# A change to a kernel

A Trainium2 kernel in Tile. Each change is traced through the code before it is run; then its result is given, and at the end why.

## The inputs

From the reference program:

~~~python
D_MODEL = 1024
BATCH = 1
SEQ = 256
DEPTH = 2
CHUNK = 64
D_MIX = D_MODEL
CONV_GROUPS = 8
CONV_GROUP_DIM = 64
W_CONV = CONV_GROUPS * CONV_GROUP_DIM
CONV_K = 3
LRU_HEADS = 8
LRU_HEAD_DIM = 64
W_LRU = LRU_HEADS * LRU_HEAD_DIM
LRU_CONV_K = 4
RG_C = 8.0
D_IN_TOT = 3 * W_CONV + 2 * W_LRU
D_FF = 3584
N_EXPERTS = 8
TOP_K = 2
N_DENSE = (DEPTH + 1) // 2
N_MOE = DEPTH // 2
EPS = 1e-6
kernel_name = "hybrid_shortconv_rglru_moe_trunk"
_drawn_inputs = setup_inputs
def setup_inputs(seed: int = 0) -> dict:
    key = jax.random.key(seed)
    ks = jax.random.split(key, 24)
    f32 = jnp.float32
    nrm = lambda k, shape, fan_in: jax.random.normal(k, shape, f32) * (fan_in ** -0.5)
    u = jax.random.uniform(ks[11], (DEPTH, W_LRU), f32, minval=0.9, maxval=0.999)
    a0 = u ** (1.0 / RG_C)
    lam = jnp.log(a0) - jnp.log1p(-a0)
    return {
        "x": jax.random.normal(ks[0], (BATCH, SEQ, D_MODEL), f32),
        "norm_mix": 1.0 + 0.02 * jax.random.normal(ks[1], (DEPTH, D_MODEL), f32),
        "norm_ffn": 1.0 + 0.02 * jax.random.normal(ks[2], (DEPTH, D_MODEL), f32),
        "norm_final": 1.0 + 0.02 * jax.random.normal(ks[3], (D_MODEL,), f32),
        "w_in": nrm(ks[4], (DEPTH, D_MODEL, D_IN_TOT), D_MODEL),
        "conv_w": nrm(ks[5], (DEPTH, CONV_K, W_CONV), CONV_K),
        "lru_conv_w": nrm(ks[6], (DEPTH, LRU_CONV_K, W_LRU), LRU_CONV_K),
        "lru_conv_b": 0.02 * jax.random.normal(ks[7], (DEPTH, W_LRU), f32),
        "lru_wa": nrm(ks[8], (DEPTH, LRU_HEADS, LRU_HEAD_DIM, LRU_HEAD_DIM), LRU_HEAD_DIM),
        "lru_ba": 0.02 * jax.random.normal(ks[9], (DEPTH, W_LRU), f32),
        "lru_wx": nrm(ks[10], (DEPTH, LRU_HEADS, LRU_HEAD_DIM, LRU_HEAD_DIM), LRU_HEAD_DIM),
        "lru_bx": 0.02 * jax.random.normal(ks[12], (DEPTH, W_LRU), f32),
        "lru_lambda": lam,
        "w_out": nrm(ks[13], (DEPTH, D_MIX, D_MODEL), D_MIX),
        "ffn_w_gate": nrm(ks[14], (N_DENSE, D_MODEL, D_FF), D_MODEL),
        "ffn_w_up": nrm(ks[15], (N_DENSE, D_MODEL, D_FF), D_MODEL),
        "ffn_w_down": nrm(ks[16], (N_DENSE, D_FF, D_MODEL), D_FF),
        "w_router": nrm(ks[17], (N_MOE, D_MODEL, N_EXPERTS), D_MODEL),
        "moe_w_gate": nrm(ks[18], (N_MOE, N_EXPERTS, D_MODEL, D_FF), D_MODEL),
        "moe_w_up": nrm(ks[19], (N_MOE, N_EXPERTS, D_MODEL, D_FF), D_MODEL),
        "moe_w_down": nrm(ks[20], (N_MOE, N_EXPERTS, D_FF, D_MODEL), D_FF),
    }
def setup_inputs(seed=0):
    import zlib
    import numpy as np
    out = dict(_drawn_inputs(seed))
    spreads = {}
    factors = {'norm_final': 8.996, 'lru_ba': 26.99, 'lru_bx': 8.0}
    for name, (base, spread) in spreads.items():
        noise = np.random.default_rng([zlib.crc32(name.encode()), seed]).standard_normal(out[name].shape)
        drawn = base * np.exp(spread * noise) if base else spread * noise
        out[name] = __import__('jax').numpy.asarray(drawn.astype(out[name].dtype))
    for name, factor in factors.items():
        out[name] = (out[name] * factor).astype(out[name].dtype)
    return out
~~~

## The kernel

This version passes the check below. Parts that the changes do not touch are left out, as marked.

~~~python
from contextlib import ExitStack
import concourse.bass as bass
import concourse.tile as tile
from concourse import mybir
from concourse._compat import with_exitstack
F32 = mybir.dt.float32
F16 = mybir.dt.float16
I32 = mybir.dt.int32
AF = mybir.ActivationFunctionType
OP = mybir.AluOpType
PSUM = bass.MemoryType.PSUM
P = 128
T = 256
D = 1024
KD = D // P
NE = 8
NG = 14
CAP = 80
EPS = 1e-6
SX = 16.0
SY = 4.0
SW = 256.0
IN_SCALE = 1.0 / (SX * SW)
OUT_SCALE = 1.0 / (SY * SW)
RAW = 11
SPLIT = 9
MOE = 28 + 3 * NG
SPARE = (("gw", "ig"), ("a", "th"), ("cs", "r"))
LEAD = (7.0, 3.0)
FIRST_SPARE = MOE + 9 + RAW
_SMALL = {}
_n = 0
for _name, _w in (("nm", 16), ("nf", 16), ("nl", 8), ("cw", 24), ("lw", 32), ("lb", 8), ("ba", 8),
                  ("bx", 8), ("lam", 8), ("wr", 64)):
    _SMALL[_name] = (_n, _n + _w)
    _n += _w
NSMALL = _n
NORMS = 40
@with_exitstack
def trunk(ctx: ExitStack, tc: tile.TileContext, x, w, small, gates, last, out):
    nc = tc.nc
    V, S, PE, G = nc.vector, nc.scalar, nc.tensor, nc.gpsimd
    const = ctx.enter_context(tc.tile_pool(name="const", bufs=1))
    rawp = ctx.enter_context(tc.tile_pool(name="rawp", bufs=RAW))
    spl = ctx.enter_context(tc.tile_pool(name="spl", bufs=SPLIT))
    wk = ctx.enter_context(tc.tile_pool(name="wk", bufs=1))
    pp = ctx.enter_context(tc.tile_pool(name="pp", bufs=4, space=PSUM))
    def t4(n, shape=(P, 4, T), dt=F32, **kw):
        return wk.tile(list(shape), dt, name=n, tag=n, **kw)
    def mm(shape=(P, 2, T), dt=F32):
        return pp.tile(list(shape), dt, name="mm", tag="mm", bufs=4)
    def acc(shape=(P, 2, T), dt=F32):
        return pp.tile(list(shape), dt, name="acc", tag="acc", bufs=4)
    xT = t4("xT", (P, KD, T))
    for k in range(0, KD, 2):
        nc.sync.dma_start(xT[:, k:k + 2], x[:, k:k + 2])
    sm = const.tile([P, NSMALL], F32, name="sm")
    nc.sync.dma_start(sm[:, :NORMS], small[:, :NORMS])
    par = {n: sm[:, a:b] for n, (a, b) in _SMALL.items()}
    raw, parts = {}, {}
    state = {"loaded": 0, "split": 0, "experts": False}
    NT = w.shape[0]
    def load(upto):
        while state["loaded"] < min(upto, NT, NT if state["experts"] else FIRST_SPARE):
            i = state["loaded"]
            at = i - FIRST_SPARE
            if 0 <= at < len(SPARE):
                raw[i] = [(slice(j * 1024, (j + 1) * 1024), t4(n, (P, 1024))) for j, n in enumerate(SPARE[at])]
            else:
                t = rawp.tile([P, 2048], F32, name="raw")
                raw[i] = [(sl, t[:, sl]) for sl in pieces(i)]
            for sl, t in raw[i]:
                nc.sync.dma_start(t, w[i][:, sl])
            state["loaded"] += 1
    def pieces(i):
        n = 2 if i in (0, NT - 2, NT - 1) else 1
        return [slice(j * 2048 // n, (j + 1) * 2048 // n) for j in range(n)]
    def split_pieces(r, t, step=2048):
        for sl, src in r:
            n = sl.stop - sl.start
            for k in range(0, n, step):
                to = slice(sl.start + k, sl.start + min(k + step, n))
                yield t[:, 0, to], t[:, 1, to], src[:, k:min(k + step, n)]
    def heads(r, t, step=2048):
        for hi, _, src in split_pieces(r, t, step):
            S.activation(hi, src, AF.Copy, scale=SW)
    def tails(r, t, step=2048):
        for hi, lo, src in split_pieces(r, t, step):
            V.scalar_tensor_tensor(lo, src, SW, hi, op0=OP.mult, op1=OP.subtract)
    def split_tile(i, r):
        t = spl.tile([P, 2, 2048], F16, name="hl")
        for piece in split_pieces(r, t):
            hi, lo, src = piece
            S.activation(hi, src, AF.Copy, scale=SW)
            V.scalar_tensor_tensor(lo, src, SW, hi, op0=OP.mult, op1=OP.subtract)
        parts[i] = [t[:, 0], t[:, 1]]
    def whole(i):
        return i >= MOE and (i - MOE) % 6 == 5
    def split(upto):
        while state["split"] < min(upto, NT):
            i = state["split"]
            load(i + 1)
            if whole(i):
                parts[i] = [t[:, k:k + D] for _, t in raw.pop(i) for k in range(0, t.shape[1], D)]
            else:
                split_tile(i, raw.pop(i))
            state["split"] += 1
            load(i + 1 + RAW)
    def gate_weights(l):
        t = t4("gw", (P, 2, 4, P))
        nc.sync.dma_start(t, gates[:, l])
        return t
    load(3)
    nc.sync.dma_start(sm[:, NORMS:], small[:, NORMS:])
    load(4)
    gw = {0: gate_weights(0)}
    load(RAW)
    jp = const.tile([P, P], I32, name="jp")
    G.iota(jp, pattern=[[1, P]], base=0, channel_multiplier=-1)
    identf = const.tile([P, P], F32, name="identf")
    V.tensor_scalar(identf, jp, 0.0, None, op0=OP.is_equal)
    onesf = const.tile([P, 1], F32, name="onesf")
    V.memset(onesf, 1.0)
    early = const.tile([P, 1], F32, name="early")
    S.activation(early, onesf, AF.Sqrt)
    nsp = const.tile([P, 8], F32, name="nsp")
    psp = const.tile([P, 8], F32, name="psp")
    lws = const.tile([P, 32], F32, name="lws")
    wrg = const.tile([P, KD, NE], F32, name="wrg")
    def constants():
        lam = par["lam"]
        lt = const.tile([P, 6, 8], F32, name="lt")
# ... lines 133 to 150 left out
    nrm = {}
    def squares(ssq, sqs):
        V.tensor_tensor(sqs[0], sqs[0], sqs[1], op=OP.add)
        V.tensor_tensor(sqs[0][:, 0:2], sqs[0][:, 0:2], sqs[0][:, 2:4], op=OP.add)
        V.tensor_tensor(ssq, sqs[0][:, 0], sqs[0][:, 1], op=OP.add)
    def rows(sqs):
        ms = acc((P, 2))
        for n, sq in enumerate(sqs):
            for c in range(2):
                PE.matmul(ms[:, c:c + 1], sq[:, c * P:(c + 1) * P], onesf, start=(n == 0 and c == 0),
                          stop=(n == len(sqs) - 1), skip_group_check=True)
        sd = wk.tile([P, 2], F32, name="sd", bufs=2)
        r = wk.tile([P, 2], F32, name="rn", bufs=2)
        V.tensor_scalar(sd, ms, 1.0 / (D * SX * SX), EPS / (SX * SX), op0=OP.mult, op1=OP.add)
        S.activation(sd, sd, AF.Sqrt)
        V.reciprocal(r, sd)
        return r, sd
    def spread(cols, o):
        for c in range(2):
            PE.transpose(o[:, c * P:(c + 1) * P], cols[:, c:c + 1].to_broadcast([P, P]), identf)
    def limited(sd):
        sdl = wk.tile([P, 2], F32, name="sdl", bufs=2)
        rl = wk.tile([P, 2], F32, name="rl", bufs=2)
        V.tensor_scalar(sdl, sd, 1.0 / (8.0 * SX), None, op0=OP.max)
        V.reciprocal(rl, sdl)
        o = mm((P, T))
        spread(rl, o)
        rs = wk.tile([P, T], F32, name="rs", bufs=2)
        S.activation(rs, o, AF.Copy)
        nrm["rs"], nrm["sdl"] = rs, sdl
    def chunk(h, k, gcol, scale):
        xs = wk.tile([P, T], F32, name="xs", bufs=2)
        V.scalar_tensor_tensor(xs, xT[:, k], gcol[:, k:k + 1], scale, op0=OP.mult, op1=OP.mult)
        S.activation(h[:, 0, k], xs, AF.Copy)
        V.tensor_tensor(h[:, 1, k], xs, h[:, 0, k], op=OP.subtract)
# ... lines 186 to 199 left out
    def residual(accs, gcol):
        sqs = [t4("uc"), t4("r")]
        h = t4("h", (P, 2, KD, T), F16)
        for d in range(KD):
            V.scalar_tensor_tensor(xT[:, d], accs[d // 2][:, d % 2], OUT_SCALE, xT[:, d], op0=OP.mult, op1=OP.add)
            chunk(h, d, gcol, nrm["rs"])
            S.activation(sqs[d // 4][:, d % 4], xT[:, d], AF.Square)
        got = {}
        def sums():
            ssq = wk.tile([P, T], F32, name="ssq")
            squares(ssq, sqs)
            r, sd = rows([ssq])
            q = wk.tile([P, 2], F32, name="q", bufs=2)
            V.scalar_tensor_tensor(q, r, IN_SCALE, nrm["sdl"], op0=OP.mult, op1=OP.mult)
            got["q"], got["sd"] = q, sd
        def finish():
            o = acc((P, T))
            spread(got["q"], o)
            nrm["rr"] = wk.tile([P, T], F32, name="rr", bufs=2)
            S.activation(nrm["rr"], o, AF.Copy)
            return got["sd"]
        return h, sums, finish
    def both(row):
        return row[:, None, :].to_broadcast([P, 2, T])
    def mm3(o, wt, cols, a_hi, a_lo, start, stop):
        PE.matmul(o, wt[0][:, cols], a_hi, start=start, stop=False, skip_group_check=True)
        PE.matmul(o, wt[0][:, cols], a_lo, start=False, stop=False, skip_group_check=True)
        PE.matmul(o, wt[1][:, cols], a_hi, start=False, stop=stop, skip_group_check=True)
    pos = {"t": 0}
    def take(n=1):
        i = pos["t"]
        pos["t"] += n
        return list(range(i, i + n))
    def proj(h, look):
        (i,) = take()
        split(i + 1)
        wt = parts.pop(i)
        o = mm()
        for k in range(KD):
            for c in range(2):
                mm3(o[:, c], wt, slice(k * 256 + c * P, k * 256 + (c + 1) * P), h[:, 0, k], h[:, 1, k],
                    start=(k == 0 and c == 0), stop=(k == KD - 1))
        split(i + 1 + look)
        return o
    def mixer(l, h, sums, finish, later):
# ... lines 245 to 254 left out
        uc = t4("uc")
# ... lines 256 to 269 left out
        ge = t4("ge")
# ... lines 271 to 278 left out
        if rr is not None:
            rr2 = wk.tile([P, T], F32, name="rr2")
            V.tensor_tensor(rr2, rr, rr, op=OP.mult)
        cs = t4("cs")
        def c_gate(s):
            o = proj(h, 2)
            sl = slice(2 * s, 2 * s + 2)
            if rr is not None:
                V.tensor_tensor(cs[:, sl], o, both(rr2), op=OP.mult)
            else:
                S.activation(cs[:, sl], o, AF.Copy, scale=IN_SCALE * IN_SCALE)
        c_gate(0)
        r, ig = t4("r"), t4("ig")
# ... lines 292 to 297 left out
        a, th = t4("a"), t4("th")
# ... lines 299 to 303 left out
        V.tensor_tensor(ig, ig, uc, op=OP.mult)
        V.scalar_tensor_tensor(th, a2, 1.0, th, op0=OP.add, op1=OP.mult)
# ... lines 306 to 308 left out
        V.tensor_tensor(th, th, ig, op=OP.mult)
        flat = lambda t: t.rearrange("p j t -> p (j t)")
        hs = t4("uc")
        V.tensor_tensor_scan(flat(hs), flat(a), flat(th), 0.0, op0=OP.mult, op1=OP.add)
        yb = wk.tile([P, 2, 4, T], F16, name="yb", tag="ge")
        yf = t4("r")
        V.scalar_tensor_tensor(yf, hs, SY, ge, op0=OP.mult, op1=OP.mult)
# ... lines 316 to 329 left out
        yc = wk.tile([P, 2, 4, T], F16, name="yc", tag="cs")
# ... lines 331 to 337 left out
        accs = [acc() for _ in range(4)]
        for n, kk in enumerate((4, 6, 0, 2)):
            (i,) = take()
            split(i + 1)
            wt = parts.pop(i)
            order = [(q, d) for q in range(2) for d in range(KD)]
            if n == 3:
                order = [(q, d) for d in range(KD) for q in range(2)]
            for q, d in order:
                y, k = (yb, kk + q - 4) if kk >= 4 else (yc, kk + q)
                mm3(accs[d // 2][:, d % 2], wt, slice(q * D + d * P, q * D + (d + 1) * P), y[:, 0, k], y[:, 1, k],
                    start=(n == 0 and q == 0 and d % 2 == 0), stop=(n == 3 and q == 1))
            split(i + 3)
        return accs
    def gate_up(ig, iu, h, n, between=None):
        if isinstance(iu, int) and iu < MOE:
            split(iu + 1)
        wts = [parts.pop(ig), parts.pop(iu)]
        if 4 * n <= 512:
            banks = [mm((P, 2, 2, n))]
            o = [[banks[0][:, a, c] for c in range(2)] for a in range(2)]
            first = {(0, 0)}
        else:
            banks = [mm((P, 2, n)) for _ in range(2)]
            o = [[banks[c][:, a] for c in range(2)] for a in range(2)]
            first = {(0, 0), (0, 1)}
        for a in range(2):
            for k in range(KD):
                for c in range(2):
                    mm3(o[a][c], wts[a], slice(k * 256 + c * P, k * 256 + (c + 1) * P), h(0, k), h(1, k),
                        start=(k == 0 and (a, c) in first), stop=(k == KD - 1))
            if a == 0 and between is not None:
                between()
        return banks
    def hidden(banks, n, hd, rr=None, tags=("ssq", "rr2")):
        for b, bank in enumerate(banks):
            if rr is not None:
                gu = wk.tile([P, 2, T], F32, name="gu", tag=("uc", "ge")[b])
                V.tensor_tensor(gu, bank, both(rr), op=OP.mult)
                bank, scale, sg, hf = gu, 1.0, gu[:, 0], gu[:, 1]
            else:
                shape = list(bank.shape[:1]) + list(bank.shape[2:])
                scale = IN_SCALE
                sg, hf = [wk.tile(shape, F32, name=f"sg{i}", tag=t) for i, t in enumerate(tags)]
            S.activation(sg, bank[:, 0], AF.Silu, scale=scale)
            if hd.dtype == F32:
                V.scalar_tensor_tensor(hd, bank[:, 1], scale * SY * SW, sg, op0=OP.mult, op1=OP.mult)
                continue
            V.scalar_tensor_tensor(hf, bank[:, 1], scale * SY, sg, op0=OP.mult, op1=OP.mult)
            sl = slice(0, 2) if len(banks) == 1 else b
            S.activation(hd[:, 0, sl], hf, AF.Copy)
            V.tensor_tensor(hd[:, 1, sl], hf, hd[:, 0, sl], op=OP.subtract)
        return hd
    def ffn(l, h, sums, finish, later):
        hh = lambda part, k: h[:, part, k]
        accs = []
        def down(g, i, hd):
            split(i + 1)
            wt = parts.pop(i)
            if g == 0:
                accs.extend(acc() for _ in range(4))
            order = [(c, d) for c in range(2) for d in range(KD)]
            if g == NG - 1:
                order = [(c, d) for d in range(KD) for c in range(2)]
            for c, d in order:
                mm3(accs[d // 2][:, d % 2], wt, slice(c * D + d * P, c * D + (d + 1) * P), hd[:, 0, c], hd[:, 1, c],
                    start=(g == 0 and c == 0 and d % 2 == 0), stop=(g == NG - 1 and c == 1))
        def space(g):
            return wk.tile([P, 2, 2, T], F16, name="hd", tag=("cs", "a", "th")[g % 3])
        waiting = []
        for g in range(NG):
            ig, iu, idn = take(3)
            banks = gate_up(ig, iu, hh, T, finish if g == 1 else None)
            split(idn + 1 + 3)
            if g == 0:
                sums()
                held = (banks, idn)
                continue
            if g == 1:
                waiting.append((0, held[1], hidden(held[0], T, space(0), nrm["rr"])))
                later()
            hd = hidden(banks, T, space(g), nrm["rr"])
            waiting.append((g, idn, hd))
            if 0 < g < NG - 1:
                down(*waiting.pop(0))
        while waiting:
            down(*waiting.pop(0))
        return accs
    def moe(l, accs, extra_load):
# ... lines 427 to 431 left out
        B = lambda n, *s, dt=F32: wk.tile([P, *s], dt, name=n)
        half = D // 2
        def yts(c, q):
            return xT[:, 4 * q + c:4 * q + c + 3:2]
        hg = wk.tile([P, 2, 2, D], F16, name="hg", tag="h")
        lg, slot, sel = B("lg", 2, NE), B("slot", 2, NE), B("sel", 2, NE, dt=F16)
        rS = B("rS", 2)
        def another(i, step):
            t = spl.tile([P, 2, 2048], F16, name="hl")
            parts[i] = [t[:, 0], t[:, 1]]
            return list(split_pieces(raw.pop(i), t, step))
        def head(piece):
            S.activation(piece[0], piece[2], AF.Copy, scale=SW)
        def tail(piece):
            V.scalar_tensor_tensor(piece[1], piece[2], SW, piece[0], op0=OP.mult, op1=OP.subtract)
        def routing():
# ... lines 448 to 451 left out
            ssq = wk.tile([P, T], F32, name="ssq")
            xg = [t4("uc"), t4("ge")]
            sqs = {}
            def residual_chunk(d):
                V.scalar_tensor_tensor(xT[:, d], accs[d // 2][:, d % 2], OUT_SCALE, xT[:, d], op0=OP.mult, op1=OP.add)
                for c in range(2):
                    PE.matmul(logit[:, c], xT[:, d, c * P:(c + 1) * P], wrg[:, d], start=(d == 0 and c == 0),
                              stop=(d == KD - 1), skip_group_check=True)
            def square(d):
                sqs[d] = ssq if d == 0 else wk.tile([P, T], F32, name="sq", tag=("xs", "rs", "rr")[d % 3], bufs=2)
                S.activation(sqs[d], xT[:, d], AF.Square)
            def add(d):
                V.tensor_tensor(ssq, ssq, sqs[d], op=OP.add)
            for p in range(4):
# ... lines 466 to 479 left out
            rk, sd = B("rk", 2, NE), wk.tile([P, 2], F32, name="sd", bufs=2)
# ... lines 481 to 498 left out
            def turn(q, c):
                tr = turned[q, c] = (acc if (q, c) == (1, 1) else mm)((P, half))
                for z in range(4):
                    PE.transpose(tr[:, z * P:(z + 1) * P], xg[q][:, z, c * P:(c + 1) * P], identf)
                S.activation(hg[:, c, 0, q * half:(q + 1) * half], tr, AF.Copy, scale=rS[:, c:c + 1])
            def rest(q, c):
                sl = slice(q * half, (q + 1) * half)
                V.scalar_tensor_tensor(hg[:, c, 1, sl], turned[q, c], rS[:, c:c + 1], hg[:, c, 0, sl], op0=OP.mult,
                                       op1=OP.subtract)
# ... lines 508 to 531 left out
        lists, got, hes = {}, {}, {}
        def gather_lists(e):
            lists[e] = wk.tile([P, 2, CAP], F16, name="oh", tag="rs", bufs=2)
            for c in range(2):
                V.tensor_scalar(lists[e][:, c], iota1, slot[:, c, e:e + 1], None, op0=OP.is_equal)
            hes[e] = wk.tile([P, KD, 2, CAP], F16, name="he", tag=("uc", "ge")[e % 2])
        def gather_products(e, q):
            o = got[e, q] = mm((P, 2, 2, CAP))
            for z in range(2):
                k = 2 * q + z
                for part in range(2):
                    for c in range(2):
                        PE.matmul(o[:, z, part], hg[:, c, part, k * P:(k + 1) * P], lists[e][:, c],
                                  start=(z == 0 and part == 0 and c == 0), stop=(c == 1), skip_group_check=True)
        def gather_parts(e, q):
            S.activation(hes[e][:, 2 * q:2 * q + 2], got.pop((e, q)), AF.Copy)
        comb = B("comb", 2, NE)
        def softmax():
            mx, ex, sv = B("mx", 2), B("ex", 2, NE), B("sv", 2)
            V.tensor_reduce(mx, lg, axis=mybir.AxisListType.X, op=OP.max)
            V.tensor_tensor(ex, lg, mx[:, :, None].to_broadcast([P, 2, NE]), op=OP.subtract)
            for c in range(2):
                V.tensor_scalar(ex[:, c], ex[:, c], rS[:, c:c + 1], 1.0 / SX, op0=OP.mult, op1=OP.mult)
            S.activation(ex, ex, AF.Exp)
            V.tensor_tensor(ex, ex, sel, op=OP.mult)
            V.tensor_reduce(sv, ex, axis=mybir.AxisListType.X, op=OP.add)
            V.reciprocal(sv, sv)
            V.tensor_scalar(sv, sv, 1.0 / SY, None, op0=OP.mult)
            V.tensor_tensor(comb, ex, sv[:, :, None].to_broadcast([P, 2, NE]), op=OP.mult)
        most, mx1, mxi, each = B("most", NE), B("mx1", 1), B("mxi", 1, dt=I32), B("each", NE, dt=I32)
        def lengths():
            total = mm((P, NE))
            for c in range(2):
                PE.matmul(total, onesq, sel[:, c], start=(c == 0), stop=(c == 1))
            V.tensor_copy(most, total)
            V.tensor_reduce(mx1, most, axis=mybir.AxisListType.X, op=OP.max)
            V.tensor_copy(mxi, mx1)
            V.tensor_copy(each, most)
        def turn_back(q):
            o = mm((P, 2, T))
            for c in range(2):
                for z in range(2):
                    PE.transpose(o[:, c, z * P:(z + 1) * P], xT[:, 2 * q + z, c * P:(c + 1) * P], identf)
            S.activation(xT[:, 2 * q:2 * q + 2], o, AF.Copy)
        sgt, back = {}, {}
        def scatter_turn(e):
            back[e] = mm((CAP, T))
            for c in range(2):
                PE.matmul(back[e][:, c * P:(c + 1) * P], lists[e][:, c], identh, start=(c == 0), stop=(c == 1),
                          skip_group_check=True)
        def scatter_copy(e):
            sgt[e] = wk.tile([CAP, T], F16, name="sgt", tag="rr", bufs=2)
            S.activation(sgt[e], back.pop(e), AF.Copy)
        steps = [(e, g) for e in range(NE) for g in range(NG)]
        eaccs = {}
        def down(e, g, i, hd):
            wt = parts.pop(i)
            if g == 0:
                eaccs[e] = [acc((CAP, half)) for _ in range(2)]
            if whole(i):
                for c in range(2):
                    for q in range(2):
                        PE.matmul(eaccs[e][q], hd[:, c], wt[c][:, q * half:(q + 1) * half], start=(g == 0 and c == 0),
                                  stop=(g == NG - 1 and c == 1), skip_group_check=True)
                return
            for c in range(2):
                for part, wpart in ((0, 0), (0, 1), (1, 0)):
                    for q in range(2):
                        PE.matmul(eaccs[e][q], hd[:, part, c], wt[wpart][:, c * D + q * half:c * D + (q + 1) * half],
                                  start=(g == 0 and c == 0 and part == 0 and wpart == 0),
                                  stop=(g == NG - 1 and c == 1 and part == 1), skip_group_check=True)
        def evacuate(e):
            ye = wk.tile([CAP, 2, D], F16, name="ye", tag="r")
            for q in range(2):
                sl = slice(q * half, (q + 1) * half)
                S.activation(ye[:, 0, sl], eaccs[e][q], AF.Copy, scale=OUT_SCALE * SY)
                V.scalar_tensor_tensor(ye[:, 1, sl], eaccs[e][q], OUT_SCALE * SY, ye[:, 0, sl], op0=OP.mult,
                                       op1=OP.subtract)
            return ye
        def combine(e, ye, c=None):
            for c in range(2) if c is None else (c,):
                for q in range(2):
                    o = mm((P, half))
                    for part in range(2):
                        PE.matmul(o, sgt[e][:, c * P:(c + 1) * P], ye[:, part, q * half:(q + 1) * half],
                                  start=(part == 0), stop=(part == 1))
                    V.scalar_tensor_tensor(yts(c, q), o.rearrange("p (n t) -> p n t", n=2), comb[:, c, e:e + 1],
                                           yts(c, q), op0=OP.mult, op1=OP.add)
        todo = {"heads": MOE + 10, "tails": MOE + 10, "n": 9}
        halves = {}
        def next_heads():
            while todo["heads"] < NT and whole(todo["heads"]):
                i = todo["heads"]
                parts[i] = [t[:, k:k + D] for _, t in raw.pop(i) for k in range(0, t.shape[1], D)]
                todo["heads"] += 1
            i = todo["heads"]
            if i == NT:
                return
            todo["heads"] += 1
            t = spl.tile([P, 2, 2048], F16, name="hl")
            halves[i] = (raw.pop(i), t)
            heads(*halves[i])
            parts[i] = [t[:, 0], t[:, 1]]
        def next_tails():
            while todo["tails"] < NT and whole(todo["tails"]):
                todo["tails"] += 1
            i = todo["tails"]
            if i == NT:
                return
            todo["tails"] += 1
            todo["n"] += 1
            tails(*halves.pop(i))
            load(i + 1 + RAW + len(SPARE))
        def groups():
            ready = None
            for n, (e, g) in enumerate(steps):
                ig, iu, idn = take(3)
                he = hes[e]
                bank = gate_up(ig, iu, lambda part, k: he[:, k, part], CAP)[0]
                if ready is not None and n > 1:
                    combine(*ready, c=(g - 1))
                    if g == 2:
                        ready = None
                if g == 4:
                    scatter_turn(e)
                if n == 1:
                    lengths()
                if e == 0 and 5 <= g < 9:
                    turn_back(g - 5)
                if 8 <= g < 12 and e + 1 < NE:
                    gather_products(e + 1, g - 8)
                if n:
                    down(*before)
                used = 2 * (n + 1) + (n + 1) // 2
                lead = LEAD[0] + (LEAD[1] - LEAD[0]) * n / (len(steps) - 1)
                k = max(1 if n == 0 else 0, used + int(lead) - todo["n"])
                sg, hf = [wk.tile([P, 2, CAP], F32, name=f"sg{j}", tag=t) for j, t in enumerate(("ssq", "rr2"))]
                hd = wk.tile([P, 2, CAP] if whole(idn) else [P, 2, 2, CAP], F32 if whole(idn) else F16, name="hdm",
                             tag="xs", bufs=2)
                for j in range(k + 2):
                    if j < k:
                        next_heads()
                    if j == 0:
                        S.activation(sg, bank[:, 0], AF.Silu, scale=IN_SCALE)
                    if j < k:
                        next_tails()
                    if j == 0:
                        V.scalar_tensor_tensor(hd if whole(idn) else hf, bank[:, 1],
                                               IN_SCALE * SY * (SW if whole(idn) else 1.0), sg, op0=OP.mult,
                                               op1=OP.mult)
                    if j == 1 and not whole(idn):
                        S.activation(hd[:, 0], hf, AF.Copy)
                        V.tensor_tensor(hd[:, 1], hf, hd[:, 0], op=OP.subtract)
                if n and before[1] == NG - 1:
                    ready = (before[0], evacuate(before[0]))
                if g == 4:
                    scatter_copy(e)
                if n == 3:
                    softmax()
                if g == 7 and e + 1 < NE:
                    gather_lists(e + 1)
                if 8 <= g < 12 and e + 1 < NE:
                    gather_parts(e + 1, g - 8)
                if n == 4:
                    counts["longest"] = nc.values_load(mxi[0:1, 0:1], min_val=0, max_val=T)
                if e == NE - 1 and g == 0:
                    extra_load()
                before = (e, g, idn, hd)
            return before
        counts = {}
        with tc.manual_schedule(engines={mybir.EngineType.PE, mybir.EngineType.DVE, mybir.EngineType.Activation}):
            routing()
            before = groups()
        longest = counts["longest"]
        with tc.If(longest > CAP):
            over = B("over", 2, NE)
            V.tensor_scalar(over, slot, float(CAP), OUT_SCALE * SY, op0=OP.is_gt, op1=OP.mult)
            V.tensor_tensor(over, over, comb, op=OP.mult)
            h = spl.tile([P, 2, KD, T], F16, name="hall", tag="hl")
            for c in range(2):
                for k in range(KD):
                    o = mm((P, 2, P))
                    for part in range(2):
                        PE.matmul(o[:, part], hg[:, c, part, k * P:(k + 1) * P], identh, start=(part == 0),
                                  stop=(part == 1), skip_group_check=True)
                    S.activation(h[:, :, k, c * P:(c + 1) * P], o, AF.Copy)
            hh = lambda part, k: h[:, part, k]
            for e in range(NE):
                count = nc.values_load(each[0:1, e:e + 1], min_val=0, max_val=T)
                with tc.If(count > CAP):
                    with tc.For_i(0, NG, 1) as g:
                        for n in range(3):
                            r = rawp.tile([P, 2048], F32, name="raw")
                            at = g * 3 + (base + e * NG * 3 + n)
                            nc.sync.dma_start(r, w[bass.ds(at, 1)].rearrange("o p c -> (o p) c"))
                            split_tile(("spill", n), [(slice(0, 2048), r)])
                        banks = gate_up(("spill", 0), ("spill", 1), hh, T)
                        hd = hidden(banks, T, wk.tile([P, 2, 2, T], F16, name="hds", tag="gw"), tags=("uc", "ge"))
                        wt = parts.pop(("spill", 2))
                        for c in range(2):
                            for q in range(2):
                                o = mm((P, half))
                                for z in range(2):
                                    for n, (part, wpart) in enumerate(((0, 0), (0, 1), (1, 0))):
                                        PE.matmul(o, hd[:, part, z, c * P:(c + 1) * P],
                                                  wt[wpart][:, z * D + q * half:z * D + (q + 1) * half],
                                                  start=(z == 0 and n == 0), stop=(z == 1 and n == 2))
                                V.scalar_tensor_tensor(yts(c, q), o.rearrange("p (n t) -> p n t", n=2),
                                                       over[:, c, e:e + 1], yts(c, q), op0=OP.mult, op1=OP.add)
        ready = B("ready", 1)
        S.activation(ready, xT[:, 0, 0:1], AF.Square)
        S.activation(ready, ready, AF.Sqrt)
        down(*before)
        combine(NE - 1, evacuate(NE - 1))
        return yts
    def routing_constants():
        V.tensor_scalar(upto, jp, 0.0, None, op0=OP.is_ge)
        V.memset(onesq, 1.0)
        V.tensor_scalar(identh, jp, 0.0, None, op0=OP.is_equal)
        G.iota(earlier, pattern=[[1, NE], [-1, NE]], base=0, channel_multiplier=0, allow_small_or_imprecise_dtypes=True)
        V.tensor_scalar(earlier, earlier, 0.0, None, op0=OP.is_gt)
        G.iota(iota1, pattern=[[1, CAP]], base=1, channel_multiplier=0, allow_small_or_imprecise_dtypes=True)
    upto = const.tile([P, P], F16, name="upto")
    onesq = const.tile([P, P], F16, name="onesq")
    identh = const.tile([P, P], F16, name="identh")
    earlier = const.tile([P, NE, NE], F32, name="earlier")
    iota1 = const.tile([P, CAP], F32, name="iota1")
    late = {}
    def gl_load():
        late["gl"] = t4("cs", (P, D))
        nc.sync.dma_start(late["gl"], last.partition_broadcast(P))
    nm, nf = par["nm"], par["nf"]
    h, sd = first_norm(nm[:, 0:8])
    V.tensor_scalar(lws, par["lw"], IN_SCALE, None, op0=OP.mult)
    def later0(sd):
        constants()
        limited(sd)
    accs = mixer(0, h, None, lambda: sd, later0)
    h, sums, finish = residual(accs, nf[:, 0:8])
    def later1():
        routing_constants()
        limited(nrm["sd1"])
    def finish1():
        nrm["sd1"] = finish()
    gw[1] = gate_weights(1)
    accs = ffn(0, h, sums, finish1, later1)
    h, sums, finish = residual(accs, nm[:, 8:16])
    accs = mixer(1, h, sums, finish, lambda sd: None)
    yts = moe(1, accs, gl_load)
    gl = late["gl"]
    half = D // 2
    fs = wk.tile([P, 2, 2], F32, name="fs")
    fr = wk.tile([P, 2], F32, name="fr")
    for c in range(2):
        for q in range(2):
            junk = t4(("a", "th")[q], (P, half))
            S.activation(junk.rearrange("p (n t) -> p n t", n=2), yts(c, q), AF.Square, accum_out=fs[:, c, q:q + 1])
        V.tensor_tensor(fr[:, c:c + 1], fs[:, c, 0:1], fs[:, c, 1:2], op=OP.add)
        V.tensor_scalar(fr[:, c:c + 1], fr[:, c:c + 1], 1.0 / D, EPS, op0=OP.mult, op1=OP.add)
        S.activation(fr[:, c:c + 1], fr[:, c:c + 1], AF.Sqrt)
        V.reciprocal(fr[:, c:c + 1], fr[:, c:c + 1])
        ot = t4(("uc", "ge")[c], (P, D))
        for q in range(2):
            sl = slice(q * half, (q + 1) * half)
            V.tensor_tensor(ot[:, sl].rearrange("p (n t) -> p n t", n=2), yts(c, q),
                            gl[:, sl].rearrange("p (n t) -> p n t", n=2), op=OP.mult)
        for q in range(2):
            sl = slice(q * half, (q + 1) * half)
            if q == 0:
                S.activation(ot[:, sl], ot[:, sl], AF.Copy, scale=fr[:, c:c + 1])
            else:
                V.tensor_scalar(ot[:, sl], ot[:, sl], fr[:, c:c + 1], None, op0=OP.mult)
            nc.sync.dma_start(out[c * P:(c + 1) * P, sl], ot[:, sl])
def _stream(np, inputs):
    f = lambda n: np.ascontiguousarray(inputs[n], dtype=None)
    w_in, w_out = f("w_in"), f("w_out")
    tiles = []
    def mix(l):
        a = w_in[l].reshape(KD, P, 5, 2, 256)[:, :, [3, 4, 0, 2, 1]]
        tiles.append(a.transpose(2, 3, 1, 0, 4).reshape(10, P, 2048))
        b = w_out[l].reshape(4, 2, P, D)[[2, 3, 0, 1]]
        tiles.append(b.transpose(0, 2, 1, 3).reshape(4, P, 2048))
    def swiglu(wg, wu, wd):
        n = wg.shape[0]
        a = [m.reshape(n, KD, P, NG, 256).transpose(0, 3, 2, 1, 4).reshape(n, NG, 1, P, 2048) for m in (wg, wu)]
        a.append(wd.reshape(n, NG, 2, P, D).transpose(0, 1, 3, 2, 4).reshape(n, NG, 1, P, 2048))
        tiles.append(np.concatenate(a, axis=2).reshape(n * NG * 3, P, 2048))
    mix(0)
    swiglu(f("ffn_w_gate"), f("ffn_w_up"), f("ffn_w_down"))
    mix(1)
    swiglu(f("moe_w_gate")[0], f("moe_w_up")[0], f("moe_w_down")[0])
    return np.concatenate(tiles, axis=0)
def _layout(np, inputs):
    a = lambda n: np.asarray(inputs[n])
    cols = lambda m: m.reshape(-1, P).T
    conv = lambda m: m.reshape(2, -1, 4, P).transpose(3, 0, 2, 1).reshape(P, -1)
    small = np.concatenate([
        cols(a("norm_mix")), cols(a("norm_ffn")), cols(a("norm_final")), conv(a("conv_w")), conv(a("lru_conv_w")),
        cols(a("lru_conv_b")), cols(a("lru_ba")), cols(a("lru_bx")), cols(a("lru_lambda")),
        a("w_router")[0].reshape(KD, P, NE).transpose(1, 0, 2).reshape(P, -1),
    ], axis=1)
    gates = np.zeros((P, 2, 2, 4, P), a("lru_wa").dtype)
    for n, name in enumerate(("lru_wa", "lru_wx")):
        m = a(name).reshape(2, 4, 2, 64, 64)
        for s in range(2):
            gates[s * 64:(s + 1) * 64, :, n, :, s * 64:(s + 1) * 64] = m[:, :, s].transpose(2, 0, 1, 3)
    x = a("x")[0].reshape(T, KD, P).transpose(2, 1, 0)
    return {"x": x, "w": _stream(np, inputs), "small": small, "gates": gates, "last": a("norm_final")}
def kernel(**inputs):
    import numpy as np
    import concourse.bacc as bacc
    from concourse.bass_utils import run_bass_kernel_spmd
    nc = bacc.Bacc("TRN2", target_bir_lowering=False, num_devices=1, dynamic_dma_scratch_size=1024)
    arrays, args = {}, []
    for name, v in _layout(np, inputs).items():
        v = np.ascontiguousarray(v)
        arrays[f"in_{name}"] = v
        args.append(nc.dram_tensor(f"in_{name}", v.shape, mybir.dt.from_np(v.dtype), kind="ExternalInput").ap())
    args.append(nc.dram_tensor("out_0", (T, D), F32, kind="ExternalOutput").ap())
# ... lines 851 to 855 left out
~~~

## The check

Each version is built for the chip and then run in the instruction-level simulator with its race detector on. The run must end, and the outputs must be finite and agree with the reference within bounds. A version can fail by a data race, a semaphore race, a deadlock, NaN or inf, wrong values, a read of memory that it has not written, or a refusal by the build. The simulator fills memory that was never written with NaN and refuses most reads of bytes that still belong to an earlier tile. Tile gives a tile its slot at its first write; tiles of one tag take their slots in the order in which the code first writes them, while other ready work may be reordered; a deadlock over slots is found when the kernel is built.

## Change 1, to the kernel above

~~~diff
--- before.py
+++ after.py
@@ -27,6 +27,8 @@
 MOE = 28 + 3 * NG
 SPARE = (("gw", "ig"), ("a", "th"), ("cs", "r"))
 LEAD = (7.0, 3.0)
+CLOSE = ((12, 2.0), (4, 1.0))
+REST = 8
 FIRST_SPARE = MOE + 9 + RAW
 _SMALL = {}
 _n = 0
@@ -73,7 +75,7 @@
                 nc.sync.dma_start(t, w[i][:, sl])
             state["loaded"] += 1
     def pieces(i):
-        n = 2 if i in (0, NT - 2, NT - 1) else 1
+        n = 2 if i in (0, NT - 3, NT - 2, NT - 1) else 1
         return [slice(j * 2048 // n, (j + 1) * 2048 // n) for j in range(n)]
     def split_pieces(r, t, step=2048):
         for sl, src in r:
@@ -87,8 +89,8 @@
     def tails(r, t, step=2048):
         for hi, lo, src in split_pieces(r, t, step):
             V.scalar_tensor_tensor(lo, src, SW, hi, op0=OP.mult, op1=OP.subtract)
-    def split_tile(i, r):
-        t = spl.tile([P, 2, 2048], F16, name="hl")
+    def split_tile(i, r, t=None):
+        t = spl.tile([P, 2, 2048], F16, name="hl") if t is None else t
         for piece in split_pieces(r, t):
             hi, lo, src = piece
             S.activation(hi, src, AF.Copy, scale=SW)
@@ -361,13 +363,15 @@
             banks = [mm((P, 2, n)) for _ in range(2)]
             o = [[banks[c][:, a] for c in range(2)] for a in range(2)]
             first = {(0, 0), (0, 1)}
-        for a in range(2):
+        sided = not (isinstance(iu, int) and iu < MOE)
+        for t in range(2):
             for k in range(KD):
-                for c in range(2):
-                    mm3(o[a][c], wts[a], slice(k * 256 + c * P, k * 256 + (c + 1) * P), h(0, k), h(1, k),
+                for n in range(2):
+                    a, c = (n, t) if sided else (t, n)
+                    mm3(o[a][c], wts[t], slice(k * 256 + n * P, k * 256 + (n + 1) * P), h(0, k), h(1, k),
                         start=(k == 0 and (a, c) in first), stop=(k == KD - 1))
-            if a == 0 and between is not None:
-                between()
+            if t == 0 and between is not None:
+                between(*banks)
         return banks
     def hidden(banks, n, hd, rr=None, tags=("ssq", "rr2")):
         for b, bank in enumerate(banks):
@@ -608,15 +612,16 @@
                 V.scalar_tensor_tensor(ye[:, 1, sl], eaccs[e][q], OUT_SCALE * SY, ye[:, 0, sl], op0=OP.mult,
                                        op1=OP.subtract)
             return ye
-        def combine(e, ye, c=None):
-            for c in range(2) if c is None else (c,):
-                for q in range(2):
-                    o = mm((P, half))
-                    for part in range(2):
-                        PE.matmul(o, sgt[e][:, c * P:(c + 1) * P], ye[:, part, q * half:(q + 1) * half],
-                                  start=(part == 0), stop=(part == 1))
-                    V.scalar_tensor_tensor(yts(c, q), o.rearrange("p (n t) -> p n t", n=2), comb[:, c, e:e + 1],
-                                           yts(c, q), op0=OP.mult, op1=OP.add)
+        def add_up(e, ye, c, q):
+            o = mm((P, half))
+            for part in range(2):
+                PE.matmul(o, sgt[e][:, c * P:(c + 1) * P], ye[:, part, q * half:(q + 1) * half],
+                          start=(part == 0), stop=(part == 1))
+            V.scalar_tensor_tensor(yts(c, q), o.rearrange("p (n t) -> p n t", n=2), comb[:, c, e:e + 1],
+                                   yts(c, q), op0=OP.mult, op1=OP.add)
+        def combine(e, ye, c):
+            for q in range(2):
+                add_up(e, ye, c, q)
         todo = {"heads": MOE + 10, "tails": MOE + 10, "n": 9}
         halves = {}
         def next_heads():
@@ -642,9 +647,10 @@
             todo["n"] += 1
             tails(*halves.pop(i))
             load(i + 1 + RAW + len(SPARE))
-        def groups():
-            ready = None
-            for n, (e, g) in enumerate(steps):
+        later = {"ready": None}
+        def groups(begin, end):
+            ready, before = later["ready"], later.get("before")
+            for n, (e, g) in list(enumerate(steps))[begin:end]:
                 ig, iu, idn = take(3)
                 he = hes[e]
                 bank = gate_up(ig, iu, lambda part, k: he[:, k, part], CAP)[0]
@@ -664,6 +670,7 @@
                     down(*before)
                 used = 2 * (n + 1) + (n + 1) // 2
                 lead = LEAD[0] + (LEAD[1] - LEAD[0]) * n / (len(steps) - 1)
+                lead = min([lead] + [x for at, x in CLOSE if n >= len(steps) - at])
                 k = max(1 if n == 0 else 0, used + int(lead) - todo["n"])
                 sg, hf = [wk.tile([P, 2, CAP], F32, name=f"sg{j}", tag=t) for j, t in enumerate(("ssq", "rr2"))]
                 hd = wk.tile([P, 2, CAP] if whole(idn) else [P, 2, 2, CAP], F32 if whole(idn) else F16, name="hdm",
@@ -682,6 +689,9 @@
                     if j == 1 and not whole(idn):
                         S.activation(hd[:, 0], hf, AF.Copy)
                         V.tensor_tensor(hd[:, 1], hf, hd[:, 0], op=OP.subtract)
+                for j in range(used + (1 if n == len(steps) - 2 else 3) - todo["n"]):
+                    next_heads()
+                    next_tails()
                 if n and before[1] == NG - 1:
                     ready = (before[0], evacuate(before[0]))
                 if g == 4:
@@ -697,11 +707,85 @@
                 if e == NE - 1 and g == 0:
                     extra_load()
                 before = (e, g, idn, hd)
-            return before
+            later["ready"], later["before"] = ready, before
+        def last_group():
+            e, g = steps[-1]
+            ig, iu, idn = take(3)
+            he = hes[e]
+            pieces = {}
+            for i in (ig, iu):
+                t = spl.tile([P, 2, 2048], F16, name="hl")
+                pieces[i] = list(split_pieces(raw.pop(i), t))
+                parts[i] = [t[:, 0], t[:, 1]]
+            parts[idn] = [t[:, k:k + D] for _, t in raw.pop(idn) for k in range(0, t.shape[1], D)]
+            hd = wk.tile([P, 2, CAP], F32, name="hdl", tag="xs", bufs=2)
+            sg = wk.tile([P, 2, CAP], F32, name="sg0", tag="ssq")
+            def unit(bank, c):
+                S.activation(sg[:, c], bank[:, 0, c], AF.Silu, scale=IN_SCALE)
+                V.scalar_tensor_tensor(hd[:, c], bank[:, 1, c], IN_SCALE * SY * SW, sg[:, c], op0=OP.mult, op1=OP.mult)
+            def between(bank):
+                down(*later["before"])
+                for n, piece in enumerate(pieces[iu]):
+                    head(piece)
+                    tail(piece)
+                unit(bank, 0)
+            for piece in pieces[ig]:
+                head(piece)
+                tail(piece)
+            bank = gate_up(ig, iu, lambda part, k: he[:, k, part], CAP, between)[0]
+            unit(bank, 1)
+            ready = B("ready", 1)
+            S.activation(ready, onesf, AF.Sqrt)
+            wt = parts.pop(idn)
+            for c in range(2):
+                for q in range(2):
+                    PE.matmul(eaccs[e][q], hd[:, c], wt[c][:, q * half:(q + 1) * half], start=False, stop=(c == 1),
+                              skip_group_check=True)
+            ye = evacuate(e)
+            gl = late["gl"]
+            fs, pre = B("fs", 2, 2), B("pre", 2)
+            fr = B("fr", 2)
+            two = lambda t: t.rearrange("p (n t) -> p n t", n=2)
+            ots = [t4(("uc", "ge")[c], (P, D)) for c in range(2)]
+            def square(c, q):
+                junk = t4(("a", "th")[q], (P, half))
+                S.activation(two(junk), yts(c, q), AF.Square, accum_out=fs[:, c, q:q + 1])
+            def rms(c):
+                V.scalar_tensor_tensor(fr[:, c:c + 1], fs[:, c, 1:2], 1.0 / D, pre[:, c:c + 1], op0=OP.mult, op1=OP.add)
+                S.activation(fr[:, c:c + 1], fr[:, c:c + 1], AF.Sqrt)
+            def put(c):
+                for q in range(2):
+                    sl = slice(q * half, (q + 1) * half)
+                    if q == 0:
+                        S.activation(ots[c][:, sl], ots[c][:, sl], AF.Copy, scale=fr[:, c:c + 1])
+                    else:
+                        V.tensor_scalar(ots[c][:, sl], ots[c][:, sl], fr[:, c:c + 1], None, op0=OP.mult)
+                    nc.sync.dma_start(out[c * P:(c + 1) * P, sl], ots[c][:, sl])
+            def scaled(c, q):
+                sl = slice(q * half, (q + 1) * half)
+                V.tensor_tensor(two(ots[c][:, sl]), yts(c, q), two(gl[:, sl]), op=OP.mult)
+            for c in range(2):
+                for q in range(2):
+                    add_up(e, ye, c, q)
+                    square(c, q)
+                    if q == 0:
+                        if c == 1:
+                            rms(0)
+                        V.tensor_scalar(pre[:, c:c + 1], fs[:, c, 0:1], 1.0 / D, EPS, op0=OP.mult, op1=OP.add)
+            scaled(0, 0)
+            V.reciprocal(fr[:, 0:1], fr[:, 0:1])
+            scaled(0, 1)
+            put(0)
+            rms(1)
+            scaled(1, 0)
+            V.reciprocal(fr[:, 1:2], fr[:, 1:2])
+            scaled(1, 1)
+            put(1)
         counts = {}
-        with tc.manual_schedule(engines={mybir.EngineType.PE, mybir.EngineType.DVE, mybir.EngineType.Activation}):
+        ordered = {mybir.EngineType.PE, mybir.EngineType.DVE, mybir.EngineType.Activation}
+        with tc.manual_schedule(engines=ordered):
             routing()
-            before = groups()
+            groups(0, len(steps) - REST)
         longest = counts["longest"]
         with tc.If(longest > CAP):
             over = B("over", 2, NE)
@@ -716,17 +800,19 @@
                                   stop=(part == 1), skip_group_check=True)
                     S.activation(h[:, :, k, c * P:(c + 1) * P], o, AF.Copy)
             hh = lambda part, k: h[:, part, k]
+            spill = [spl.tile([P, 2, 2048], F16, name="spill", tag="hl") for _ in range(3)]
             for e in range(NE):
                 count = nc.values_load(each[0:1, e:e + 1], min_val=0, max_val=T)
                 with tc.If(count > CAP):
                     with tc.For_i(0, NG, 1) as g:
                         for n in range(3):
-                            r = rawp.tile([P, 2048], F32, name="raw")
                             at = g * 3 + (base + e * NG * 3 + n)
-                            nc.sync.dma_start(r, w[bass.ds(at, 1)].rearrange("o p c -> (o p) c"))
-                            split_tile(("spill", n), [(slice(0, 2048), r)])
+                            r = [(slice(j * 1024, (j + 1) * 1024), t4(t, (P, 1024))) for j, t in enumerate(SPARE[0])]
+                            for sl, t in r:
+                                G.dma_start(t, w[bass.ds(at, 1)].rearrange("o p c -> (o p) c")[:, sl])
+                            split_tile(("spill", n), r, spill[n])
                         banks = gate_up(("spill", 0), ("spill", 1), hh, T)
-                        hd = hidden(banks, T, wk.tile([P, 2, 2, T], F16, name="hds", tag="gw"), tags=("uc", "ge"))
+                        hd = hidden(banks, T, wk.tile([P, 2, 2, T], F16, name="hds", tag="r"), tags=("a", "th"))
                         wt = parts.pop(("spill", 2))
                         for c in range(2):
                             for q in range(2):
@@ -738,12 +824,9 @@
                                                   start=(z == 0 and n == 0), stop=(z == 1 and n == 2))
                                 V.scalar_tensor_tensor(yts(c, q), o.rearrange("p (n t) -> p n t", n=2),
                                                        over[:, c, e:e + 1], yts(c, q), op0=OP.mult, op1=OP.add)
-        ready = B("ready", 1)
-        S.activation(ready, xT[:, 0, 0:1], AF.Square)
-        S.activation(ready, ready, AF.Sqrt)
-        down(*before)
-        combine(NE - 1, evacuate(NE - 1))
-        return yts
+        with tc.manual_schedule(engines=ordered):
+            groups(len(steps) - REST, len(steps) - 1)
+            last_group()
     def routing_constants():
         V.tensor_scalar(upto, jp, 0.0, None, op0=OP.is_ge)
         V.memset(onesq, 1.0)
@@ -774,34 +857,10 @@
     def finish1():
         nrm["sd1"] = finish()
     gw[1] = gate_weights(1)
-    accs = ffn(0, h, sums, finish1, later1)
+    accs = ffn(0, h, sums, lambda *_: finish1(), later1)
     h, sums, finish = residual(accs, nm[:, 8:16])
     accs = mixer(1, h, sums, finish, lambda sd: None)
-    yts = moe(1, accs, gl_load)
-    gl = late["gl"]
-    half = D // 2
-    fs = wk.tile([P, 2, 2], F32, name="fs")
-    fr = wk.tile([P, 2], F32, name="fr")
-    for c in range(2):
-        for q in range(2):
-            junk = t4(("a", "th")[q], (P, half))
-            S.activation(junk.rearrange("p (n t) -> p n t", n=2), yts(c, q), AF.Square, accum_out=fs[:, c, q:q + 1])
-        V.tensor_tensor(fr[:, c:c + 1], fs[:, c, 0:1], fs[:, c, 1:2], op=OP.add)
-        V.tensor_scalar(fr[:, c:c + 1], fr[:, c:c + 1], 1.0 / D, EPS, op0=OP.mult, op1=OP.add)
-        S.activation(fr[:, c:c + 1], fr[:, c:c + 1], AF.Sqrt)
-        V.reciprocal(fr[:, c:c + 1], fr[:, c:c + 1])
-        ot = t4(("uc", "ge")[c], (P, D))
-        for q in range(2):
-            sl = slice(q * half, (q + 1) * half)
-            V.tensor_tensor(ot[:, sl].rearrange("p (n t) -> p n t", n=2), yts(c, q),
-                            gl[:, sl].rearrange("p (n t) -> p n t", n=2), op=OP.mult)
-        for q in range(2):
-            sl = slice(q * half, (q + 1) * half)
-            if q == 0:
-                S.activation(ot[:, sl], ot[:, sl], AF.Copy, scale=fr[:, c:c + 1])
-            else:
-                V.tensor_scalar(ot[:, sl], ot[:, sl], fr[:, c:c + 1], None, op0=OP.mult)
-            nc.sync.dma_start(out[c * P:(c + 1) * P, sl], ot[:, sl])
+    moe(1, accs, gl_load)
 def _stream(np, inputs):
     f = lambda n: np.ascontiguousarray(inputs[n], dtype=None)
     w_in, w_out = f("w_in"), f("w_out")
@@ -811,15 +870,19 @@
         tiles.append(a.transpose(2, 3, 1, 0, 4).reshape(10, P, 2048))
         b = w_out[l].reshape(4, 2, P, D)[[2, 3, 0, 1]]
         tiles.append(b.transpose(0, 2, 1, 3).reshape(4, P, 2048))
-    def swiglu(wg, wu, wd):
+    def swiglu(wg, wu, wd, sided=False):
         n = wg.shape[0]
-        a = [m.reshape(n, KD, P, NG, 256).transpose(0, 3, 2, 1, 4).reshape(n, NG, 1, P, 2048) for m in (wg, wu)]
+        if sided:
+            a = [np.stack([wg, wu]).reshape(2, n, KD, P, NG, 2, P).transpose(1, 4, 5, 3, 2, 0, 6)
+                 .reshape(n, NG, 2, P, 2048)]
+        else:
+            a = [m.reshape(n, KD, P, NG, 256).transpose(0, 3, 2, 1, 4).reshape(n, NG, 1, P, 2048) for m in (wg, wu)]
         a.append(wd.reshape(n, NG, 2, P, D).transpose(0, 1, 3, 2, 4).reshape(n, NG, 1, P, 2048))
         tiles.append(np.concatenate(a, axis=2).reshape(n * NG * 3, P, 2048))
     mix(0)
     swiglu(f("ffn_w_gate"), f("ffn_w_up"), f("ffn_w_down"))
     mix(1)
-    swiglu(f("moe_w_gate")[0], f("moe_w_up")[0], f("moe_w_down")[0])
+    swiglu(f("moe_w_gate")[0], f("moe_w_up")[0], f("moe_w_down")[0], sided=True)
     return np.concatenate(tiles, axis=0)
 def _layout(np, inputs):
     a = lambda n: np.asarray(inputs[n])
~~~

### Trace

1. The hunks, in order.
 - Constants: adds `CLOSE` and `REST = 8`.
 - `pieces`: tile NT-3 now arrives in two halves.
 - `split_tile`: takes an optional destination tile.
 - `gate_up`: adds the `sided` order, and `between(*banks)`. PSUM tag `mm`.
 - `combine`: cut into `add_up` and `combine(e, ye, c)`. Tags `mm`, `r`, and xT.
 - `groups(begin, end)`: state kept in `later`, a capped lead, and extra `next_heads`/`next_tails`. Tags `hl`, `raw`.
 - `last_group`: the last group plus the final norm. Tags `hl`, `xs`, `ssq`, `r`, `uc`, `ge`, `a`, `th`, `cs` and PSUM tag `mm`, among others.
 - Spill block: moved before the last 8 steps. Uses three `spill` tiles of tag `hl`, sources in `gw`/`ig`, `hds` in `r`, temporaries in `a`/`th`, and DMA on `G`.
 - The old tail is removed, `finish1` is wrapped, and the `_stream` layout gets a `sided` form.

2. Layout against use. The stacked array has axes (which, n, KD, P, NG, side, m). The transpose (1,4,5,3,2,0,6) gives (n, NG, side, P, KD, which, m), so tile t is side t and its columns are k*256 + which*128 + m. `a, c = (n, t) if sided else (t, n)` with `wts[t]` and columns `k * 256 + n * P` makes which = a and side = c. This agrees. The loop variable `n` hides the parameter, whose last use is the `banks` shape above it. Dense calls have `iu < MOE`, so they keep the old order and the old layout.

3. Do the start flags still clear each bank exactly once, first? For CAP, 4*80 = 320 ≤ 512, so there is one bank and first = {(0,0)}. Its first matmul is t=0, k=0, n=0, which is (0,0). Later column blocks meet clear bits and overwrite, as the Trainium skill's PSUM page states for a matmul without `first_mm`. For T the banks go by c: (0,0) opens bank 0, and in the sided order (0,1) is the first matmul of t=1 in bank 1. Both are right.

4. `between(*banks)` passes two banks at ffn g=1. The callee is `lambda *_: finish1()`, which accepts them. In `last_group`, `between(bank)` gets the single CAP bank.

5. Split counts in `groups`. Each pair of steps has five hi/lo tiles and one whole tile. `used = 2 * (n + 1) + (n + 1) // 2`.
 - n=0: used 2, todo 9, lead 7, so k=1 (the max) and todo becomes 10; the extra loop has 2+3-10 < 0 trips.
 - n=99: used 250, int(lead) 3, todo 253.
 - n=100: used 252, lead 2, k=1 gives 254, extra 1 gives 255.
 - n=103: used 208+52 = 260, todo 263. Tiles 261 to 263 are 52*5+3, so indices 312, 313, 314: gate, up and down of step 104.
 - n=108: used 272, todo 275. n=109: used 275, todo 278, indices 330 to 332.
 - n=110: used 277, k = 277+1-278 = 0, and the extra limit used+1 = 278 gives none.
 So indices 333, 334 and 335 stay in `raw` for `last_group`, which pops exactly those. The whole tile 329 enters `parts` when `next_heads` steps past it to reach 330, before its `down` at step 110. All loads are requested once `next_tails` reaches i = NT-15.

6. State across the cut at n=104, which is e=7, g=6. The pending `before` is step 103, whose down tile 311 is whole, so its raw tile stays held. `ready` for expert 6 was set at n=98 and cleared at g=2, so `ye` in tag `r` is free. `hes[7]` lives in `ge`, `sgt[7]` in `rr`, `gl` in `cs` (loaded at n=98), and `eaccs[7]` in two `acc` banks. Does the spill block need the slot of any of these? It uses `gw`, `ig`, `r`, `a`, `th`, `hl` and `mm`, and a tag of its own, `over`. The spare raw tiles that sat in `gw`, `ig`, `a`, `th`, `cs`, `r` (MOE+20 to 22) were consumed long before. The old temporaries `uc`/`ge` would have needed the slot of `hes[7]`; `tags=("a", "th")` avoids that.

7. Slots of `hl`: nine. Live at the branch are three split tiles (step 5), plus `hall` and three `spill`, seven in all. `hall` is 2*8*256*2 = 8192 bytes, the size of an `hl` tile. The `spill` tiles are first written inside the loop, each by its split before it is read, for every e. This closes on the printed lines.

8. Slots of `raw`: eleven. `load(i + 1 + RAW + len(SPARE))` at i = 314 has asked for tiles up to 328 before the branch. Held then are 311 and 315 to 324, which is eleven. Tiles 325 to 328 wait for slots that only steps after the branch release. Could that close a cycle? The spill block takes no `raw` slot any more and issues `G.dma_start`, so nothing within it waits behind those loads on the sync queue, and steps 104 on need 315 first, already resident. The cycle would need the conditional to hold back later instructions until all earlier-written loads have run. Tile makes a conditional a discrete unit that is not interleaved, which allows these loads to follow it. This is the main uncertainty.

9. Operands of the new DMA: HBM to SBUF in fp32, no cast, issued from GpSimd, which is legal. Two [128,1024] halves per tile, 128 rows of 4 KiB each. `dynamic_dma_scratch_size=1024` is small, and the Trainium skill's hang page warns of too many descriptors on the Pool queue. At 16 bytes each, 1024 bytes on 16 partitions would hold 1024 descriptors if the size counts per partition; one transfer emits about 144 per side. A single transfer then fits, though the unit is not printed (part of `kernel` is left out).

10. PSUM in `last_group`: `unit(bank, 0)` reads c=0 of both gate and up, complete after t=0. The t=1 matmuls then write the same bank. Tile orders same-bank accesses of different engines, and the t=1 blocks meet clear bits and overwrite. Order on ACT: heads of ig, then heads of iu, Silu c=0, Silu c=1. PE: t=0, `down(before)`, t=1. No engine waits for something behind itself.

11. Tiles in `last_group`. `hdl` takes the `xs` slot of step 109's `hd`, released by `down` in step 110; step 110's `hd` holds the other. The whole down tile has two 1024-column pieces, so `wt` has two entries. The fp32 `hd` carries SY*SW as in `groups`. The accumulating matmuls use `start=False` onto groups opened at g=0.

12. Final norm. `pre[c]` is fs0/D + EPS, written at q=0. `rms(0)` runs at c=1, q=0, after `square(0, 1)`. `rms(1)` runs after the loop. Each `fr` column gets Sqrt, then reciprocal, before `put(c)`. `ots[1]` takes `ge` only after the last read of `hes[7]`; `ots[0]` takes `uc`, free since expert 6. The values equal the old tail's up to rounding.

13. Removed waits: the old code ran `down(*before)` and `combine` after the branch. The new second `manual_schedule` does the same work after it, and additions into xT commute up to rounding. New space is the 2-column `pre`; the sum is skipped.

14. No step reached a failure. The riskiest new access is the set of `raw` loads 325 to 328 pending over the conditional; `G.dma_start(t, ...)` into `gw`/`ig` tiles keeps the branch clear of them. A slot deadlock there is the likeliest way to be wrong, then the GpSimd descriptor scratch. The forecast is a pass.

Verdict before the run: it passes the check (chance of passing: 72 in 100).

### Result

The version passed the check. It also gave the right result on a Trainium2 chip.

## Why change 1 passed

A near version deadlocked:

~~~text
DeadlockException: Deadlock detected!
Tile hall_18850 (needed by I-18846, BassTileConditionalBlock from kernel.py::790) is waiting for a slot of tag 'hl' of pool 'spl' (bufs=9); only 3 of that tag's slots are held (by hl_18728, hl_18839, hl_18842), but this control-flow block can't start until as many are free as its body uses.
If the tiles on a line above must be live at the same time, raise bufs= for their tag or give some of them another tag.
  line 913, in kernel: with tile.TileContext(nc) as tc:
~~~

From that version to this one:

~~~diff
--- before.py
+++ after.py
@@ -29,5 +29,5 @@
 LEAD = (7.0, 3.0)
 CLOSE = ((12, 2.0), (4, 1.0))
-REST = 3
+REST = 8
 FIRST_SPARE = MOE + 9 + RAW
 _SMALL = {}
@@ -90,6 +90,6 @@
         for hi, lo, src in split_pieces(r, t, step):
             V.scalar_tensor_tensor(lo, src, SW, hi, op0=OP.mult, op1=OP.subtract)
-    def split_tile(i, r):
-        t = spl.tile([P, 2, 2048], F16, name="hl")
+    def split_tile(i, r, t=None):
+        t = spl.tile([P, 2, 2048], F16, name="hl") if t is None else t
         for piece in split_pieces(r, t):
             hi, lo, src = piece
@@ -801,4 +801,5 @@
                     S.activation(h[:, :, k, c * P:(c + 1) * P], o, AF.Copy)
             hh = lambda part, k: h[:, part, k]
+            spill = [spl.tile([P, 2, 2048], F16, name="spill", tag="hl") for _ in range(3)]
             for e in range(NE):
                 count = nc.values_load(each[0:1, e:e + 1], min_val=0, max_val=T)
@@ -809,6 +810,6 @@
                             r = [(slice(j * 1024, (j + 1) * 1024), t4(t, (P, 1024))) for j, t in enumerate(SPARE[0])]
                             for sl, t in r:
-                                nc.sync.dma_start(t, w[bass.ds(at, 1)].rearrange("o p c -> (o p) c")[:, sl])
-                            split_tile(("spill", n), r)
+                                G.dma_start(t, w[bass.ds(at, 1)].rearrange("o p c -> (o p) c")[:, sl])
+                            split_tile(("spill", n), r, spill[n])
                         banks = gate_up(("spill", 0), ("spill", 1), hh, T)
                         hd = hidden(banks, T, wk.tile([P, 2, 2, T], F16, name="hds", tag="r"), tags=("a", "th"))
~~~

The weak place is moving the spill block ahead of the last steps: it now needs `hl` slots while the main loop still holds some. The message gives the rule: the block "can't start until as many are free as its body uses". Of nine slots, three were held, leaving six.

The near version still let `split_tile` create a fresh `hl` tile on every call: three per written expert body, eight bodies, beside `hall`. How the builder totals these is not printed. It asked for more than six. The first kernel wrote the same fresh tiles and passed, likely because its branch came after every `groups` step and the pending last tile was whole, with no `hl` held.

Change 1 has `spill = [spl.tile([P, 2, 2048], F16, name="spill", tag="hl") for _ in range(3)]` and passes `spill[n]`. The body then needs `hall` plus three, four slots, within the six. `REST` does not explain it: by count three split tiles are held after step 103 and equally after step 108. The move to `G.dma_start` frees no `hl` slot; with `REST = 8`, tiles 325 to 328 still wait for `raw` slots, but the body takes none. `REST = 8` with the spill loads on the sync queue is not run.

The trace in hindsight. Step 7 decided it: three held plus `hall` plus three `spill` is seven of nine, and the three held in the message, after step 108 of the near version, agree with its count. It did not say what fresh tiles per call would have cost, and step 14 ranked the `raw` loads above `hl`, the slot tag that deadlocked in the near version. 

The result settles step 8's doubt about the conditional holding back loads. Step 9's doubt about descriptor scratch is settled only as far as the build. Step 9 rested on a guess at the scratch unit, with part of `kernel` left out. Whether the overflow branch ran with these inputs is not printed, so its values remain unshown.

To carry over. When a conditional block is moved to where a pool's slots are still held by tiles that its body does not use, count the held slots of each tag and require that as many are free as the block's body uses for new tiles, or all of the tag's slots if it has more new tiles than slots, hoisting tiles that repeated bodies can share.
